# A change to a kernel

A Trainium2 kernel in Tile for eight cores. Each change is traced through the code before it is run; then its result is given, and at the end why.

## The inputs

From the reference program:

~~~python
D_MODEL = 1024
BATCH = 1
SEQ = 1024
DEPTH = 1
SSM_EXPAND = 2
SSM_D_INNER = SSM_EXPAND * D_MODEL
SSM_HEAD_DIM = 64
SSM_HEADS = SSM_D_INNER // SSM_HEAD_DIM
SSM_GROUPS = 8
SSM_STATE = 128
SSM_CONV = 4
SSM_CHUNK = 256
SSM_XBC = SSM_D_INNER + 2 * SSM_GROUPS * SSM_STATE
SC_WIDTH = D_MODEL
SC_CONV = 3
D_IN_PROJ = SSM_D_INNER + SSM_XBC + SSM_HEADS + 4 * SC_WIDTH
SPLIT_Z = SSM_D_INNER
SPLIT_XBC = SPLIT_Z + SSM_XBC
SPLIT_DT = SPLIT_XBC + SSM_HEADS
SPLIT_SCB = SPLIT_DT + SC_WIDTH
SPLIT_SCC = SPLIT_SCB + SC_WIDTH
SPLIT_SCX = SPLIT_SCC + SC_WIDTH
N_BRANCH = 2
DN_ALPHA = (2 * DEPTH) ** 0.25
DN_BETA = (8 * DEPTH) ** -0.25
LN_EPS = 1e-5
RMS_EPS = 1e-5
DT_MIN = 1e-3
DT_MAX = 1e-1
kernel_name = "hybrid_ssd_shortconv_gated_merge"
_drawn_inputs = setup_float32
def setup_float32(seed: int = 0) -> dict:
    key = jax.random.key(0)
    ks = jax.random.split(key, 20)
    f32 = jnp.float32
    nrm = lambda k, shape, sc: jax.random.normal(k, shape, f32) * sc
    u_dt = jax.random.uniform(ks[7], (DEPTH, SSM_HEADS), f32)
    dt0 = jnp.exp(u_dt * (math.log(DT_MAX) - math.log(DT_MIN)) + math.log(DT_MIN))
    dt_bias = dt0 + jnp.log(-jnp.expm1(-dt0))
    return {
        "x": nrm(ks[0], (BATCH, SEQ, D_MODEL), 1.0),
        "c": nrm(ks[1], (BATCH, D_MODEL), 1.0),
        "w_mod": nrm(ks[2], (DEPTH, D_MODEL, 3 * D_MODEL), 0.5 * D_MODEL ** -0.5),
        "b_mod": nrm(ks[3], (DEPTH, 3 * D_MODEL), 0.01),
        "w_in": nrm(ks[4], (DEPTH, D_MODEL, D_IN_PROJ), D_MODEL ** -0.5),
        "conv_ssm_w": nrm(ks[5], (DEPTH, SSM_CONV, SSM_XBC), SSM_CONV ** -0.5),
        "conv_ssm_b": nrm(ks[6], (DEPTH, SSM_XBC), 0.01),
        "dt_bias": dt_bias,
        "a_log": jnp.log(jax.random.uniform(ks[8], (DEPTH, SSM_HEADS), f32, 1.0, 16.0)),
        "d_skip": 1.0 + nrm(ks[9], (DEPTH, SSM_HEADS), 0.1),
        "ssm_norm_w": 1.0 + nrm(ks[10], (DEPTH, SSM_D_INNER), 0.1),
        "conv_sc_w": nrm(ks[11], (DEPTH, SC_CONV, SC_WIDTH), SC_CONV ** -0.5),
        "w_branch_a": nrm(ks[12], (DEPTH, SSM_D_INNER, D_MODEL), DN_BETA * SSM_D_INNER ** -0.5),
        "w_branch_b": nrm(ks[13], (DEPTH, SC_WIDTH, D_MODEL), DN_BETA * SC_WIDTH ** -0.5),
        "w_gate": nrm(ks[14], (DEPTH, D_MODEL, N_BRANCH * D_MODEL), D_MODEL ** -0.5),
        "b_gate": nrm(ks[15], (DEPTH, N_BRANCH * D_MODEL), 0.01),
        "w_out": nrm(ks[16], (DEPTH, D_MODEL, D_MODEL), DN_BETA * D_MODEL ** -0.5),
        "ln_g": 1.0 + nrm(ks[17], (DEPTH, D_MODEL), 0.1),
        "ln_b": nrm(ks[18], (DEPTH, D_MODEL), 0.01),
    }
def setup_float32(seed=0):
    import zlib
    import numpy as np
    out = dict(_drawn_inputs(seed))
    spreads = {}
    factors = {'b_mod': 8.0,
     'conv_ssm_b': 8.0,
     'd_skip': 8.0,
     'ssm_norm_w': 6.386,
     'b_gate': 30.065,
     'ln_b': 5.848}
    for name, (base, spread) in spreads.items():
        noise = np.random.default_rng([zlib.crc32(name.encode()), seed]).standard_normal(out[name].shape)
        drawn = base * np.exp(spread * noise) if base else spread * noise
        out[name] = __import__('jax').numpy.asarray(drawn.astype(out[name].dtype))
    for name, factor in factors.items():
        out[name] = (out[name] * factor).astype(out[name].dtype)
    return out
def setup_inputs():
    return {k: jnp.asarray(v).astype(jnp.bfloat16) for k, v in setup_float32(0).items()}
~~~

## The kernel

This version passes the check below. Lines that stand in the diff are not repeated here, as marked.

~~~python
from concourse import mybir
import concourse.bass as bass
from concourse.libnrt import logical_to_physical_core_id, PhysicalAddress, get_fabric
A = mybir.AluOpType
AF = mybir.ActivationFunctionType
BF = mybir.dt.bfloat16
F32 = mybir.dt.float32
I32 = mybir.dt.int32
AX = mybir.AxisListType
SP = mybir.EngineType.SP
POOL = mybir.EngineType.Pool
ALPHA = 2.0 ** 0.25
ALLC = ("core_a", "core_b", "hbm")
def input_shard_spec():
    return {
        "c": (None, ALLC),
        "w_mod": (None, ALLC, None),
        "dt_bias": (None, ALLC),
        "a_log": (None, ALLC),
        "d_skip": (None, ALLC),
        "ssm_norm_w": (None, ALLC),
        "conv_sc_w": (None, None, ALLC),
    }
def core_address(logical, node):
    return PhysicalAddress.from_phys(
        logical_to_physical_core_id(logical, node, trn_type="TRN2"), node_id=node)
def route_mask(a, b):
    return get_fabric().get_dma_mask(a.rid, int(a.se_id), b.rid, int(b.se_id))
def kernel(tc, ins, outs):
    nc = tc.nc
    groups = [list(range(8))]
    V, S, P, T, SY = nc.vector, nc.scalar, nc.gpsimd, nc.tensor, nc.sync
    def after(a, b, sync=True):
        kind = mybir.DependencyClass.Sync if sync else mybir.DependencyClass.NoSync
        tc.add_manual_dep(a.ins, b.ins.name, mybir.DependencyInfo(kind, mybir.DependencyReason.DATA))
# ... lines 36 to 42 stand in the diff
            return wp.tile(shape, dt, name=name, tag=name, bufs=bufs)
        def ps(tag, shape, dt=F32):
            return pp.tile(shape, dt, name="p_" + tag, tag=tag, bufs={"mm": 3, "tr": 2, "cs": 2, "y": 1}[tag])
        modall = keep("modall", [128, 8, 16], F32)
        gatall = keep("gatall", [128, 8, 8], F32)
        ub = keep("ub", [128, 2, 8, 512])
        uT = [ub[:, h] for h in range(2)]
        yrecv = [keep(f"yrecv{h}", [128, 8, 192]) for h in range(2)]
# ... lines 51 to 57 stand in the diff
            def broadcast(slot, out, src, **kw):
                inc = cc.remote_dma_broadcast_einops(out, src, remote_sem=cc.sems[slot], **kw)
                cc.wait_inc(cc.sems[slot], inc, acquire=[out])
            gather_all = dict(repeat="R p f -> S p R f")
            wmod = wo[:, 0:3, :].rearrange("p a b -> p (a b)")
            xo = keep("xo", [128, 1024])
            ccol = keep("ccol", [128, 1])
# ... lines 65 to 72 stand in the diff
            win_d = ins["w_in"][0].rearrange("(k p) n -> p k n", p=128)
# ... lines 74 to 82 stand in the diff
            ones = keep("ones", [128, 128])
            P.memset(ones[:], 1.0)
            def select(dst, src, op, step=1):
                P.affine_select(out=dst, in_=src, pattern=[[step, 128]], compare_op=op, fill=0.0,
                                base=0, channel_multiplier=-step)
            select(ident[:], ones[:], A.is_equal)
            warm = keep("warm", [128, 1])
            S.activation(warm[:], ones[:, 0:1], AF.Identity)
            mhalf = keep("mhalf", [128, 4], F32)
            P.memset(mhalf[:], -0.5)
            def rsqrt(v, n):
                y = work("rs_y", [128, 4], F32)
                P.tensor_tensor(y[:, 0:n], v, mhalf[:, 0:n], op=A.pow)
                return y[:, 0:n]
            p_mod = ps("cs", [128, 24])
            modv = keep("modv", [128, 24], F32)
            for j in range(16):
# ... lines 100 to 119 stand in the diff
            st = keep("ln_st", [128, 12], F32)
            mv = keep("ln_mv", [128, 2], F32)
            for q in range(2):
                V.bn_stats(st[:, 6 * q:6 * q + 6], xo[:, 512 * q:512 * q + 512])
            V.bn_aggr(mv[:], st[:])
            V.tensor_scalar(mv[:, 1:2], mv[:, 1:2], 1e-5, None, op0=A.add)
            r = rsqrt(mv[:, 1:2], 1)
            xn = keep("xn", [128, 1024])
            for q in range(2):
                V.tensor_scalar(xn[:, 512 * q:512 * q + 512], xo[:, 512 * q:512 * q + 512], mv[:, 0:1], r,
                                op0=A.subtract, op1=A.mult)
# ... lines 131 to 141 stand in the diff
            usend = keep("usend", [128, 2, 8, 64])
            for k in range(8):
                src = pts[k % 2][:, k // 2, :].rearrange("p (h t) -> p h t", h=2)
                if k % 2 == 0:
                    last_u = V.tensor_scalar(usend[:, :, k, :], src, ss_[:, 8 + k:9 + k], ss_[:, k:k + 1],
                                             op0=A.mult, op1=A.add)
                else:
                    last_us = S.activation(usend[:, :, k, :], src, AF.Identity, scale=ss_[:, 8 + k:9 + k],
                                 bias=ss_[:, k:k + 1])
# ... lines 151 to 165 stand in the diff
                SY.dma_start(out=wb[:, 2 * q:2 * q + 2, :], in_=wbd[:, 2 * q:2 * q + 2, :])
            wad = ins["w_branch_a"][0].rearrange("(k p) n -> p k n", p=128)
            for q in range(4):
                SY.dma_start(out=wa_lo[:, 2 * q:2 * q + 2, :], in_=wad[:, 2 * q:2 * q + 2, :])
            lng = keep("lng", [128, 512])
            lnb = keep("lnb", [128, 512])
            for c in range(2):
# ... lines 173 to 204 stand in the diff
                p = ps("mm", [128, 512])
                for k in range(8):
                    T.matmul(p[:], w[:, k, :], uv[h][:, :, k, :], start=k == 0, stop=k == 7)
                return p
            def conv_x(t, h):
                p = proj(wx[t], h)
                if h:
                    P.tensor_copy(raw[t][:, 0:3], raw[t][:, 512:515])
                S.activation(raw[t][:, 3:515], p[:], AF.Copy)
# ... lines 214 to 359 stand in the diff
                    S.activation(ysend[h][:, :, c, :], pt[:, c, :].rearrange("p (s t) -> p s t", t=64),
                                 AF.Copy, scale=nrm[:, c:c + 1])
# ... lines 362 to 394 stand in the diff
            gbc = xn
            for c in range(2):
                pgb = ps("mm", [128, 4, 128])
                for k in range(4):
                    dg = work("dg", [128, 128])
                    V.tensor_scalar(dg[:], ident[:], gat[:, 4 * c + k:4 * c + k + 1], None, op0=A.mult)
                    T.matmul(pgb[:, k, :], ones[:], dg[:], start=True, stop=True)
                S.activation(gbc[:, 512 * c:512 * c + 512], pgb[:].rearrange("p a b -> p (a b)"), AF.Copy,
                             scale=0.5 / ALPHA)
            for k in range(8):
                (V if k < 4 else P).tensor_tensor(wo[:, k, :], wo[:, k, :], gbc[:], op=A.mult)
            pair = keep("pair", [128, 128], F32)
            P.memset(pair[:], 0.0)
# ... lines 408 to 423 stand in the diff
                po = ps("y", [128, 512])
                for c in range(2):
                    T.matmul(po[64 * c:64 * c + 64, :], ident[:, ts], xo[:, 512 * c:512 * c + 512],
                             start=True, stop=False)
                pb = ps("mm", [128, 8, 64])
                for m in range(8):
                    for r in range(8):
                        T.matmul(pb[:, m, :], wb[:, r, 128 * m:128 * m + 128], yr[:, r, 2, :],
                                 start=r == 0, stop=r == 7)
                mb = work("mb", [128, 8, 64])
                V.scalar_tensor_tensor(mb[:], th[:, 8:16, ts], 1.0, pb[:], op0=A.add, op1=A.mult)
                pa = ps("mm", [128, 8, 64])
                for m in range(8):
                    for k in range(16):
                        T.matmul(pa[:, m, :], (wa_lo if k < 8 else wa_hi)[:, k % 8, 128 * m:128 * m + 128], yr[:, k // 2, k % 2, :],
                                 start=k == 0, stop=k == 15)
                ma = work("ma", [128, 8, 64])
                V.scalar_tensor_tensor(ma[:], th[:, 0:8, ts], 1.0, pa[:], op0=A.add, op1=A.mult)
                mx = work("mx", [128, 8, 64])
                V.tensor_tensor(mx[:], ma[:], mb[:], op=A.add)
                for k in range(8):
                    for c in range(2):
# ... lines 446 to 454 stand in the diff
                ms = work("oms", [128, 2], F32)
                V.tensor_copy(ms[:], pst[:])
                var = work("ovar", [128, 1], F32)
# ... lines 458 to 467 stand in the diff
                recv = cg.sems[h]
                for arm in tc.SwitchCoreId([POOL]):
                    node = arm.node_id_4
                    r = arm.logical % 8
                    base = arm.logical - r
                    root = core_address(base, node)
                    cg.remote_dma(fin[h][:, r, :], ot[:], remote_sem=recv, pid=root.pnc, routing_id=root.rid,
                                  dma_engine_mask=route_mask(arm.pa, root))
                    if r == 0:
                        total = sum(bin(route_mask(core_address(base + q, node), root)).count("1")
                                    for q in range(8))
                        cg.wait_inc(recv, total, acquire=[fin[h]])
                od = outs[0][0].rearrange("(h r t) (c f) -> h c t r f", h=2, r=8, c=2)
                for c in range(2):
                    SY.dma_start(out=od[h, c], in_=fin[h][64 * c:64 * c + 64, :, :])
        with tc.collective(replica_groups=groups, shared_outs=fin, sems=2, stream="gather") as cg:
            for h in range(2):
                store(cg, h, merge(h))
~~~

## The check

Each version is built for the chip and then run in the instruction-level simulator with its race detector on. The run must end, and the outputs must be finite and agree with the reference within bounds. A version can fail by a data race, a semaphore race, a deadlock, NaN or inf, wrong values, a read of memory that it has not written, or a refusal by the build. The simulator fills memory that was never written with NaN and refuses most reads of bytes that still belong to an earlier tile. Tile gives a tile its slot at its first write; tiles of one tag take their slots in the order in which the code first writes them, while other ready work may be reordered; a deadlock over slots is found when the kernel is built.

## Change 1, to the kernel above

~~~diff
--- before.py
+++ after.py
@@ -36,7 +36,7 @@
     with tc.sbuf_pool(name="keep", bufs=1) as kp, \
             tc.sbuf_pool(name="work", bufs=2) as wp, \
             tc.psum_pool(name="ps", bufs=1) as pp, \
-            tc.manual_schedule(engines={SP}):
+            tc.manual_schedule():
         def keep(name, shape, dt=BF):
             return kp.tile(shape, dt, name=name)
         def work(name, shape, dt=BF, bufs=2):
@@ -51,7 +51,7 @@
         wa_lo = keep("wa_lo", [128, 8, 1024])
         wa_hi = ub[:].rearrange("p h r f -> p (h r f)").rearrange("p (k n) -> p k n", k=8)
         wo = keep("wo", [128, 8, 1024])
-        win = keep("win", [128, 10240])
+        win = keep("win", [128, 10272])
         fin = [win[:, 4096 * h:4096 * h + 4096].rearrange("p (r f) -> p r f", r=8) for h in range(2)]
         shared = [modall[:], gatall[:]] + uT + [t[:] for t in yrecv]
         with tc.collective(replica_groups=groups, shared_outs=shared, sems=6) as cc:
@@ -65,8 +65,9 @@
             S.dma_start(out=wmod[:, 0:1024], in_=ins["w_mod"][0, :, 0:1024])
             S.dma_start(out=ccol[:], in_=ins["c"].rearrange("o p -> p o"))
             S.dma_start(out=wmod[:, 1024:2048], in_=ins["w_mod"][0, :, 1024:2048])
-            rows2 = keep("rows2", [24, 128])
-            S.dma_start(out=rows2[:], in_=ins["b_mod"][0].rearrange("(k f) -> k f", f=128))
+            rows2 = keep("rows2", [40, 128])
+            S.dma_start(out=rows2[0:24, :], in_=ins["b_mod"][0].rearrange("(k f) -> k f", f=128))
+            S.dma_start(out=rows2[24:40, :], in_=ins["b_gate"][0].rearrange("(k f) -> k f", f=128))
             pid = SY.partition_id()
             for h in range(2):
                 SY.dma_start(out=xo[64 * h:64 * h + 64, :], in_=ins["x"][0, bass.ds(pid * 64 + 512 * h, 64), :])
@@ -74,9 +75,9 @@
             def load_win(off, base, n):
                 t = win[:, off:off + 8 * n].rearrange("p (k n) -> p k n", k=8)
                 return t, SY.dma_start(out=t, in_=win_d[:, :, bass.ds(pid * n + base, n)])
-            w_xs, _ = load_win(0, 2048, 256)
-            w_dt = keep("w_dt", [128, 8, 4])
-            SY.dma_start(out=w_dt[:], in_=win_d[:, :, bass.ds(pid * 4 + 6144, 4)])
+            w_z = win[:, 8192:10272].rearrange("p (k n) -> p k n", k=8)
+            SY.dma_start(out=w_z[:, :, 0:256], in_=win_d[:, :, bass.ds(pid * 256, 256)])
+            SY.dma_start(out=w_z[:, :, 256:260], in_=win_d[:, :, bass.ds(pid * 4 + 6144, 4)])
             ident = keep("ident", [128, 128])
             triu = keep("triu", [128, 128])
             slow = keep("slow", [128, 128])
@@ -100,20 +101,14 @@
                 T.matmul(p_mod[:, j:j + 1], wmod[:, 128 * j:128 * j + 128], ccol[:], start=True, stop=True)
             modv_i = V.tensor_copy(modv[:, 0:16], p_mod[:, 0:16])
             broadcast(0, modall[:], modv[:, 0:16], **gather_all)
-            w_B, ld = load_win(2048, 4096, 128)
-            after(ld, modv_i)
-            rows = keep("rows", [41, 128])
-            cw, cbi = ins["conv_ssm_w"][0], ins["conv_ssm_b"][0]
-            for t in range(2):
-                SY.dma_start(out=rows[4 * t:4 * t + 4, :], in_=cw[:, bass.ds(pid * 256 + 128 * t, 128)])
-            SY.dma_start(out=rows[8:12, :], in_=cw[:, bass.ds(pid * 128 + 2048, 128)])
-            SY.dma_start(out=rows[12:16, :], in_=cw[:, bass.ds(pid * 128 + 3072, 128)])
-            SY.dma_start(out=rows[16:18, :], in_=cbi[bass.ds(pid * 256, 256)].rearrange("(k f) -> k f", f=128))
-            SY.dma_start(out=rows[18:19, :], in_=cbi[bass.ds(pid * 128 + 2048, 128)].unsqueeze(0))
-            SY.dma_start(out=rows[19:20, :], in_=cbi[bass.ds(pid * 128 + 3072, 128)].unsqueeze(0))
-            SY.dma_start(out=rows[20:36, :], in_=ins["b_gate"][0].rearrange("(k f) -> k f", f=128))
-            SY.dma_start(out=rows[36:39, :], in_=ins["conv_sc_w"][0])
-            SY.dma_start(out=rows[39:41, :], in_=ins["ssm_norm_w"][0].rearrange("(k f) -> k f", f=128))
+            wg = keep("wg", [128, 8, 2048])
+            wgd = ins["w_gate"][0].rearrange("(k p) n -> p k n", p=128)
+            def load_wg(q, width=256):
+                return SY.dma_start(out=wg[:, :, width * q:width * q + width],
+                                    in_=wgd[:, :, width * q:width * q + width])
+            after(load_wg(0), modv_i)
+            load_wg(1)
+            w_xs, _ = load_win(0, 2048, 256)
             hv = keep("hv", [128, 12])
             for q, nm in enumerate(("dt_bias", "a_log", "d_skip")):
                 SY.dma_start(out=hv[:, 4 * q:4 * q + 4], in_=ins[nm][0:1, :].broadcast_to([128, 4]))
@@ -131,11 +126,13 @@
             pts = [ps("tr", [128, 4, 128], BF) for _ in range(2)]
             for k in range(8):
                 T.transpose(pts[k % 2][:, k // 2, :], xn[:, 128 * k:128 * k + 128], ident[:])
-            p_r2 = ps("cs", [128, 24], BF)
-            T.transpose(p_r2[:], rows2[:], ident[0:24, 0:24])
-            col2 = keep("col2", [128, 24], F32)
+            p_r2 = ps("cs", [128, 40], BF)
+            T.transpose(p_r2[:], rows2[:], ident[0:40, 0:40])
+            col2 = keep("col2", [128, 40], F32)
             V.tensor_copy(col2[:], p_r2[:])
             V.tensor_scalar(col2[:, 8:16], col2[:, 8:16], 1.0, None, op0=A.add)
+            bgb = keep("bgb", [128, 16])
+            V.tensor_copy(bgb[:], col2[:, 24:40])
             ss_ = keep("ss_", [128, 16], F32)
             V.tensor_reduce(ss_[:], modall[:].rearrange("p r f -> p f r"), axis=AX.X, op=A.add)
             V.tensor_tensor(ss_[:], ss_[:], col2[:, 0:16], op=A.add)
@@ -151,15 +148,25 @@
             for h in range(2):
                 broadcast(1 + h, uT[h], usend[:, h].rearrange("p k t -> p (k t)"), **gather_all)
             uv = [u.rearrange("p r (k t) -> p r k t", t=64) for u in uT]
-            w_C, ld = load_win(3072, 5120, 128)
+            w_B, ld = load_win(2048, 4096, 128)
             after(ld, last_u)
             after(ld, last_us)
-            w_z, _ = load_win(4096, 0, 256)
-            w_sc = [load_win(6144 + 1024 * q, 6176 + 1024 * q, 128)[0] for q in range(4)]
-            wg = keep("wg", [128, 8, 2048])
-            wgd = ins["w_gate"][0].rearrange("(k p) n -> p k n", p=128)
-            for q in range(8):
-                SY.dma_start(out=wg[:, :, 256 * q:256 * q + 256], in_=wgd[:, :, 256 * q:256 * q + 256])
+            rows = keep("rows", [25, 128])
+            cw, cbi = ins["conv_ssm_w"][0], ins["conv_ssm_b"][0]
+            for t in range(2):
+                SY.dma_start(out=rows[4 * t:4 * t + 4, :], in_=cw[:, bass.ds(pid * 256 + 128 * t, 128)])
+            SY.dma_start(out=rows[8:12, :], in_=cw[:, bass.ds(pid * 128 + 2048, 128)])
+            SY.dma_start(out=rows[12:16, :], in_=cw[:, bass.ds(pid * 128 + 3072, 128)])
+            SY.dma_start(out=rows[16:18, :], in_=cbi[bass.ds(pid * 256, 256)].rearrange("(k f) -> k f", f=128))
+            SY.dma_start(out=rows[18:19, :], in_=cbi[bass.ds(pid * 128 + 2048, 128)].unsqueeze(0))
+            SY.dma_start(out=rows[19:20, :], in_=cbi[bass.ds(pid * 128 + 3072, 128)].unsqueeze(0))
+            SY.dma_start(out=rows[20:23, :], in_=ins["conv_sc_w"][0])
+            SY.dma_start(out=rows[23:25, :], in_=ins["ssm_norm_w"][0].rearrange("(k f) -> k f", f=128))
+            w_C, _ = load_win(3072, 5120, 128)
+            w_sc = [load_win(4096 + 1024 * q, 6176 + 1024 * q, 128)[0] for q in range(4)]
+            SY.dma_start(out=wmod[:, 2048:3072], in_=ins["w_mod"][0, :, 2048:3072])
+            for q in range(2, 8):
+                load_wg(q)
             wb = keep("wb", [128, 8, 1024])
             wbd = ins["w_branch_b"][0].rearrange("(k p) n -> p k n", p=128)
             for q in range(4):
@@ -173,32 +180,78 @@
                 cs = slice(512 * c, 512 * c + 512)
                 SY.dma_start(out=lng[64 * c:64 * c + 64, :], in_=ins["ln_g"][0:1, cs].broadcast_to([64, 512]))
                 SY.dma_start(out=lnb[64 * c:64 * c + 64, :], in_=ins["ln_b"][0:1, cs].broadcast_to([64, 512]))
+            th = keep("gth", [128, 16, 128])
+            gate_ps = [None]
+            def gate_tile(m):
+                if m % 4 == 0:
+                    gate_ps[0] = ps("mm", [128, 4, 128])
+                p, q = gate_ps[0], m // 4
+                for k in range(8):
+                    T.matmul(p[:, m % 4, :], wg[:, k, 128 * m:128 * m + 128], usend[:, :, k, :],
+                             start=k == 0, stop=k == 7)
+                if m % 4 == 3:
+                    V.tensor_tensor(p[:], p[:], bgb[:, 4 * q:4 * q + 4].unsqueeze(2).broadcast_to([128, 4, 128]),
+                                    op=A.add)
+                    S.activation(th[:, 4 * q:4 * q + 4, :], p[:], AF.Tanh, scale=0.5)
             select(triu[:], ones[:], A.is_ge)
             select(slow[:], ones[:], A.is_gt, -1)
-            p_rows = ps("cs", [128, 41], BF)
-            T.transpose(p_rows[:], rows[:], ident[0:41, 0:41])
-            col = keep("col", [128, 41], F32)
-            after(V.tensor_copy(col[:], p_rows[:]), last_u, sync=False)
-            scw, nrm = col[:, 36:39], col[:, 39:41]
-            bgb = keep("bgb", [128, 16])
-            V.tensor_copy(bgb[:], col[:, 20:36])
-            cxw = [[col[:, 4 * t + k:4 * t + k + 1] for k in range(4)] for t in range(4)]
-            cxb = [col[:, 16 + t:17 + t] for t in range(4)]
             raw = [keep(f"raw{t}", [128, 515]) for t in range(4)]
             act = [keep(f"act{t}", [128, 1024]) for t in range(4)]
             cx = keep("cx", [128, 1026])
             for t in range(4):
                 P.memset(raw[t][:, 0:3], 0.0)
             P.memset(cx[:, 0:2], 0.0)
+            hvf = keep("hvf", [128, 12], F32)
+            V.tensor_copy(hvf[:], hv[:])
+            ea = keep("ea", [128, 4], F32)
+            S.activation(ea[:], hvf[:, 4:8], AF.Exp)
+            dsk = keep("dsk", [128, 4])
+            V.tensor_copy(dsk[:], hvf[:, 8:12])
+            for m in range(4):
+                gate_tile(m)
+            zg = keep("zg", [128, 8, 256])
+            dtv = keep("dtv", [128, 8, 4], F32)
+            for j in range(8):
+                p = ps("mm", [128, 260])
+                for k in range(8):
+                    for c in range(2):
+                        T.matmul(p[64 * c:64 * c + 64, :], uv[j // 4][:, 2 * (j % 4) + c, k, :], w_z[:, k, :],
+                                 start=k == 0, stop=k == 7)
+                V.tensor_copy(zg[:, j, :], p[:, 0:256])
+                V.tensor_tensor(dtv[:, j, :], p[:, 256:260], hvf[:, 0:4], op=A.add)
+            p_rows = ps("cs", [128, 25], BF)
+            T.transpose(p_rows[:], rows[:], ident[0:25, 0:25])
+            col = keep("col", [128, 25], F32)
+            V.tensor_copy(col[:], p_rows[:])
+            scw, nrm = col[:, 20:23], col[:, 23:25]
+            cxw = [[col[:, 4 * t + k:4 * t + k + 1] for k in range(4)] for t in range(4)]
+            cxb = [col[:, 16 + t:17 + t] for t in range(4)]
+            S.activation(dtv[:], dtv[:], AF.Softplus)
+            am = keep("am", [128, 8, 4])
+            V.scalar_tensor_tensor(am[:], dtv[:], -1.0, ea[:].unsqueeze(1).broadcast_to([128, 8, 4]),
+                                   op0=A.mult, op1=A.mult)
+            dth = keep("dth", [128, 8, 4])
+            V.tensor_copy(dth[:], dtv[:])
+            L = keep("L", [128, 8, 4, 128])
+            edt = keep("edt", [128, 3, 8, 4], F32)
+            tob = keep("tob", [128, 8, 4])
+            def decays():
+                p2 = ps("cs", [128, 3, 8, 4])
+                for q, m in enumerate((triu, ones, slow)):
+                    T.matmul(p2[:, q], m[:], am[:], start=True, stop=True)
+                S.activation(edt[:], p2[:], AF.Exp)
+                V.tensor_copy(tob[:], edt[:, 2])
+            rhs = {}
+            def make_rh(j, eng):
+                rhs[j] = work("rh", [128, 4, 128], bufs=4)
+                eng.tensor_tensor(rhs[j][:], triu[:].unsqueeze(1).broadcast_to([128, 4, 128]),
+                                  am[:, j, :].unsqueeze(2).broadcast_to([128, 4, 128]), op=A.mult)
+            def make_L(j):
+                pseg = ps("cs", [128, 4, 128])
+                T.matmul(pseg[:], slow[:], rhs.pop(j)[:], start=True, stop=True)
+                S.activation(L[:, j], pseg[:], AF.Exp)
             wx = [w_xs[:, :, 0:128], w_xs[:, :, 128:256], w_B, w_C]
-            zg = keep("zg", [128, 8, 256])
             ysend = [keep(f"ysend{h}", [128, 8, 3, 64]) for h in range(2)]
-            silu_gate = []
-            def silu(out, in_):
-                i = S.activation(out, in_, AF.Silu)
-                for g in silu_gate:
-                    after(i, g, sync=False)
-                return i
             def b512(tag="b512", bufs=6):
                 return work(tag, [128, 512], bufs=bufs)
             def proj(w, h):
@@ -214,146 +267,101 @@
                 acc = b512()
                 S.activation(acc[:], p[:], AF.Identity, scale=cxw[t][3], bias=cxb[t])
                 for k in (2, 1, 0):
-                    nxt = b512()
-                    V.scalar_tensor_tensor(nxt[:], raw[t][:, k:k + 512], cxw[t][k], acc[:],
+                    V.scalar_tensor_tensor(acc[:], raw[t][:, k:k + 512], cxw[t][k], acc[:],
                                            op0=A.mult, op1=A.add)
-                    acc = nxt
                 return acc
-            def proj_z(h):
-                for q in range(2):
-                    p = ps("mm", [128, 2, 256])
-                    for i in range(2):
-                        tt = 4 * q + 2 * i
-                        for k in range(8):
-                            for c in range(2):
-                                T.matmul(p[64 * c:64 * c + 64, i, :], uv[h][:, tt + c, k, :], w_z[:, k, :],
-                                         start=k == 0, stop=k == 7)
-                    j = 4 * h + 2 * q
-                    silu(zg[:, j:j + 2, :], p[:])
-            def proj_sc(h):
+            def silu_x(t, h, acc):
+                S.activation(act[t][:, 512 * h:512 * h + 512], acc[:], AF.Silu)
+            def conv_silu_x(t, h):
+                silu_x(t, h, conv_x(t, h))
+            sc = {}
+            def sc_c(h):
+                p = proj(w_sc[1], h)
+                sc["c"] = b512()
+                S.activation(sc["c"][:], p[:], AF.Copy)
+            def sc_x(h):
                 o = 512 * h
-                pc = proj(w_sc[1], h)
-                scc = b512()
-                S.activation(scc[:], pc[:], AF.Copy)
-                px = proj(w_sc[2], h)
-                V.tensor_tensor(cx[:, 2 + o:2 + o + 512], px[:], scc[:], op=A.mult)
-                pg = proj(w_sc[3], h)
-                g1 = b512()
-                silu(g1[:], pg[:])
-                acc = b512()
+                p = proj(w_sc[2], h)
+                V.tensor_tensor(cx[:, 2 + o:2 + o + 512], p[:], sc["c"][:], op=A.mult)
+                acc = sc["v"] = b512()
                 V.tensor_scalar(acc[:], cx[:, o:o + 512], scw[:, 0:1], None, op0=A.mult)
                 for k in range(1, 3):
-                    nxt = b512()
-                    V.scalar_tensor_tensor(nxt[:], cx[:, o + k:o + k + 512], scw[:, k:k + 1], acc[:],
+                    V.scalar_tensor_tensor(acc[:], cx[:, o + k:o + k + 512], scw[:, k:k + 1], acc[:],
                                            op0=A.mult, op1=A.add)
-                    acc = nxt
-                gv = b512()
-                V.tensor_tensor(gv[:], g1[:], acc[:], op=A.mult)
-                pb = proj(w_sc[0], h)
-                V.tensor_tensor(ysend[h][:, :, 2, :], pb[:].rearrange("p (s t) -> p s t", t=64),
-                                gv[:].rearrange("p (s t) -> p s t", t=64), op=A.mult)
-            L = keep("L", [128, 8, 4, 128])
-            def decays():
-                p = ps("cs", [128, 8, 4])
-                for j in range(8):
-                    for k in range(8):
-                        for c in range(2):
-                            T.matmul(p[64 * c:64 * c + 64, j, :], uv[j // 4][:, 2 * (j % 4) + c, k, :], w_dt[:, k, :],
-                                     start=k == 0, stop=k == 7)
-                hvf = keep("hvf", [128, 12], F32)
-                after(V.tensor_copy(hvf[:], hv[:]), last_u, sync=False)
-                dtv = keep("dtv", [128, 8, 4], F32)
-                bc = lambda ap: ap.unsqueeze(1).broadcast_to([128, 8, 4])
-                V.tensor_tensor(dtv[:], p[:], bc(hvf[:, 0:4]), op=A.add)
-                S.activation(dtv[:], dtv[:], AF.Softplus)
-                ea = keep("ea", [128, 4], F32)
-                S.activation(ea[:], hvf[:, 4:8], AF.Exp)
-                am = keep("am", [128, 8, 4])
-                V.scalar_tensor_tensor(am[:], dtv[:], -1.0, bc(ea[:]), op0=A.mult, op1=A.mult)
-                rhs = []
-                for j in range(8):
-                    rh = work("rh", [128, 4, 128], bufs=3)
-                    (P if j in (2, 5, 7) else V).tensor_tensor(
-                        rh[:], triu[:].unsqueeze(1).broadcast_to([128, 4, 128]),
-                        am[:, j, :].unsqueeze(2).broadcast_to([128, 4, 128]), op=A.mult)
-                    pseg = ps("cs", [128, 4, 128])
-                    T.matmul(pseg[:], slow[:], rh[:], start=True, stop=True)
-                    last = S.activation(L[:, j], pseg[:], AF.Exp)
-                    if j == 0:
-                        dth = keep("dth", [128, 8, 4])
-                        V.tensor_copy(dth[:], dtv[:])
-                        dsk = keep("dsk", [128, 4])
-                        V.tensor_copy(dsk[:], hvf[:, 8:12])
-                        p2 = ps("tr", [128, 3, 8, 4])
-                        for q, m in enumerate((triu, ones, slow)):
-                            T.matmul(p2[:, q], m[:], am[:], start=True, stop=True)
-                        edt = keep("edt", [128, 3, 8, 4], F32)
-                        S.activation(edt[:], p2[:], AF.Exp)
-                        tob = keep("tob", [128, 8, 4])
-                        V.tensor_copy(tob[:], edt[:, 2])
-                silu_gate.append(last)
-                return dth, dsk, edt, tob
-            states = [None]
+            def sc_g(h):
+                p = proj(w_sc[3], h)
+                g = b512()
+                S.activation(g[:], p[:], AF.Silu)
+                V.tensor_tensor(sc["v"][:], g[:], sc["v"][:], op=A.mult)
+            def sc_b(h):
+                p = proj(w_sc[0], h)
+                V.tensor_tensor(ysend[h][:, :, 2, :], p[:].rearrange("p (s t) -> p s t", t=64),
+                                sc["v"][:].rearrange("p (s t) -> p s t", t=64), op=A.mult)
+            states = {}
+            prep = {}
             def hb(ap, n=64):
                 return ap.unsqueeze(2).broadcast_to([128, 4, n])
-            def ssd_chunk(j, ybuf, ss, jj):
+            def chunk_in(j):
                 cs = slice(128 * j, 128 * j + 128)
                 ptr = ps("tr", [128, 3, 128], BF)
                 for q, t in enumerate((0, 1, 2)):
                     T.transpose(ptr[:, q, :], act[t][:, cs], ident[:])
+                pcs = ps("cs", [128, 128])
+                T.matmul(pcs[:], act[2][:, cs], act[3][:, cs], start=True, stop=True)
                 xb = work("xb", [128, 3, 128])
                 S.activation(xb[:], ptr[:], AF.Copy)
                 x4 = xb[:, 0:2, :].rearrange("p a (b c) -> p (a b) c", c=64)
+                cbm = work("cbm", [128, 128])
+                V.tensor_tensor(cbm[:], pcs[:], triu[:], op=A.mult)
+                M = work("M", [128, 4, 128])
+                V.tensor_tensor(M[:], L[:, j], cbm[:].unsqueeze(1).broadcast_to([128, 4, 128]), op=A.mult)
                 xdt = work("xdt", [128, 4, 64])
                 V.tensor_tensor(xdt[:], x4, hb(dth[:, j, :]), op=A.mult)
                 xw = work("xw", [128, 4, 64])
                 P.tensor_tensor(xw[:], xdt[:], hb(tob[:, j, :]), op=A.mult)
                 xd = work("xd", [128, 4, 64])
                 P.tensor_tensor(xd[:], x4, hb(dsk[:]), op=A.mult)
-                pcs = ps("cs", [128, 128])
-                T.matmul(pcs[:], act[2][:, cs], act[3][:, cs], start=True, stop=True)
-                cbm = work("cbm", [128, 128])
-                V.tensor_tensor(cbm[:], pcs[:], triu[:], op=A.mult)
-                M = work("M", [128, 4, 128])
-                V.tensor_tensor(M[:], L[:, j], cbm[:].unsqueeze(1).broadcast_to([128, 4, 128]), op=A.mult)
+                prep[j] = xb, xdt, xw, xd, M
+            ybufs = [work("ybuf", [128, 4, 256]) for _ in range(2)]
+            sums = [keep(f"ysum{h}", [128, 4], F32) for h in range(2)]
+            def chunk_out(j):
+                cs = slice(128 * j, 128 * j + 128)
+                xb, xdt, xw, xd, M = prep.pop(j)
                 py = ps("y", [128, 2, 4, 64])
+                if j > 0:
+                    T.matmul(py[:, 1], act[3][:, cs], states[j - 1][:], start=True, stop=True)
+                if j < 7:
+                    psn = ps("cs", [128, 4, 64])
+                    T.matmul(psn[:], xb[:, 2, :], xw[:], start=True, stop=True)
                 for h in range(4):
                     T.matmul(py[:, 0, h, :], M[:, h, :], xdt[:, h, :], start=True, stop=True)
-                y1 = work("y1", [128, 4, 64])
+                if j < 7:
+                    st = states[j] = work("state", [128, 4, 64], bufs=3)
+                    if j > 0:
+                        sd = work("sd", [128, 4, 64], F32, bufs=1)
+                        P.tensor_tensor(sd[:], states[j - 1][:], hb(edt[:, 1, j, :]), op=A.mult)
+                        V.tensor_tensor(st[:], psn[:], sd[:], op=A.add)
+                    else:
+                        V.tensor_copy(st[:], psn[:])
                 if j > 0:
-                    T.matmul(py[:, 1], act[3][:, cs], states[-1][:], start=True, stop=True)
                     y0 = work("y0", [128, 4, 64])
                     V.tensor_tensor(y0[:], py[:, 1], hb(edt[:, 0, j, :]), op=A.mult)
                     P.tensor_tensor(xd[:], y0[:], xd[:], op=A.add)
-                    V.tensor_tensor(y1[:], py[:, 0], xd[:], op=A.add)
-                else:
-                    V.tensor_tensor(y1[:], py[:, 0], xd[:], op=A.add)
-                if j < 7:
-                    psn = ps("cs", [128, 4, 64])
-                    T.matmul(psn[:], xb[:, 2, :], xw[:], start=True, stop=True)
-                    st = work("state", [128, 4, 64], bufs=3)
-                    if j > 0:
-                        sd = work("sd", [128, 4, 64], F32, bufs=1)
-                        P.tensor_tensor(sd[:], states[-1][:], hb(edt[:, 1, j, :]), op=A.mult)
-                        V.tensor_tensor(st[:], psn[:], sd[:], op=A.add)
-                    else:
-                        V.tensor_copy(st[:], psn[:])
-                    states.append(st)
-                V.tensor_tensor(ybuf[:, jj, :], y1[:].rearrange("p a b -> p (a b)"), zg[:, j, :], op=A.mult)
+                y1 = work("y1", [128, 4, 64])
+                V.tensor_tensor(y1[:], py[:, 0], xd[:], op=A.add)
+                yb = ybufs[j // 4][:, j % 4, :]
+                V.tensor_tensor(yb, y1[:].rearrange("p a b -> p (a b)"), zg[:, j, :], op=A.mult)
                 sq = work("sq", [128, 256], bufs=1)
-                S.activation(sq[:], ybuf[:, jj, :], AF.Square, accum_out=ss[:, jj:jj + 1])
-            def ssd(h):
-                ybuf = work("ybuf", [128, 4, 256], bufs=1)
-                ss = work("ss", [128, 4], F32)
-                for jj in range(4):
-                    ssd_chunk(4 * h + jj, ybuf, ss, jj)
+                S.activation(sq[:], yb, AF.Square, accum_out=sums[j // 4][:, j % 4:j % 4 + 1])
+            def half_norm(h):
                 ve = work("ss_e", [128, 4], F32)
-                V.tensor_scalar(ve[:], ss[:], 1.0 / 256, 1e-5, op0=A.mult, op1=A.add)
-                r = rsqrt(ve[:], 4)
+                V.tensor_scalar(ve[:], sums[h][:], 1.0 / 256, 1e-5, op0=A.mult, op1=A.add)
+                return rsqrt(ve[:], 4)
+            def half_out(h, r):
                 pt = ps("tr", [128, 2, 512], BF)
                 for jj in range(4):
                     yn = work("yn", [128, 256])
-                    V.tensor_scalar(yn[:], ybuf[:, jj, :], r[:, jj:jj + 1], None, op0=A.mult)
+                    V.tensor_scalar(yn[:], ybufs[h][:, jj, :], r[:, jj:jj + 1], None, op0=A.mult)
                     for c in range(2):
                         T.transpose(pt[:, c, 128 * jj:128 * jj + 128], yn[:, 128 * c:128 * c + 128], ident[:])
                 for c in range(2):
@@ -362,33 +370,84 @@
             def exchange(h):
                 broadcast(3 + h, yrecv[h][:], ysend[h][:].rearrange("p s c t -> p s (c t)"),
                           rearrange="R P S F -> S P R F")
-            order = (0, 1, 2, 3)
-            dth, dsk, edt, tob = decays()
-            accs = [conv_x(t, 0) for t in order]
-            for t in order:
-                silu(act[t][:, 0:512], accs[t][:])
-            proj_z(0)
-            ssd(0)
-            for t in order:
-                a = conv_x(t, 1)
-                silu(act[t][:, 512:1024], a[:])
-            proj_sc(0)
+            for j, e in enumerate((V, V, P, P)):
+                make_rh(j, e)
+            accs = [conv_x(0, 0)]
+            decays()
+            make_L(0)
+            make_L(1)
+            make_rh(4, V)
+            make_rh(5, V)
+            accs.append(conv_x(1, 0))
+            make_L(2)
+            make_L(3)
+            make_rh(6, P)
+            make_rh(7, P)
+            accs.append(conv_x(2, 0))
+            make_L(4)
+            make_L(5)
+            accs.append(conv_x(3, 0))
+            make_L(6)
+            make_L(7)
+            for t in (2, 3, 0, 1):
+                silu_x(t, 0, accs[t])
+            for q in range(2):
+                S.activation(zg[:, 4 * q:4 * q + 4, :], zg[:, 4 * q:4 * q + 4, :], AF.Silu)
+            conv_silu_x(2, 1)
+            chunk_in(0)
+            gate_tile(4)
+            gate_tile(5)
+            chunk_in(1)
+            conv_silu_x(3, 1)
+            chunk_out(0)
+            gate_tile(6)
+            gate_tile(7)
+            chunk_in(2)
+            conv_silu_x(0, 1)
+            chunk_out(1)
+            gate_tile(8)
+            gate_tile(9)
+            chunk_in(3)
+            conv_silu_x(1, 1)
+            chunk_out(2)
+            gate_tile(10)
+            gate_tile(11)
+            chunk_in(4)
+            sc_c(0)
+            chunk_out(3)
+            r0 = half_norm(0)
+            sc_x(0)
+            chunk_in(5)
+            half_out(0, r0)
+            sc_g(0)
+            chunk_out(4)
+            sc_b(0)
+            chunk_in(6)
+            sc_c(1)
+            chunk_out(5)
             exchange(0)
-            proj_z(1)
-            SY.dma_start(out=wmod[:, 2048:3072], in_=ins["w_mod"][0, :, 2048:3072])
+            sc_x(1)
+            chunk_in(7)
             p_gat = ps("cs", [128, 8])
             for j in range(8):
                 T.matmul(p_gat[:, j:j + 1], wmod[:, 2048 + 128 * j:2176 + 128 * j], ccol[:], start=True, stop=True)
             V.tensor_copy(modv[:, 16:24], p_gat[:])
+            broadcast(5, gatall[:], modv[:, 16:24], **gather_all)
             wod = ins["w_out"][0].rearrange("(k p) n -> p k n", p=128)
             for q in range(4):
                 SY.dma_start(out=wo[:, 2 * q:2 * q + 2, :], in_=wod[:, 2 * q:2 * q + 2, :])
-            proj_sc(1)
+            sc_g(1)
+            chunk_out(6)
+            sc_b(1)
             for q in range(4):
                 SY.dma_start(out=wa_hi[:, 2 * q:2 * q + 2, :], in_=wad[:, 8 + 2 * q:10 + 2 * q, :])
-            ssd(1)
+            gate_tile(12)
+            chunk_out(7)
+            r1 = half_norm(1)
+            for m in (13, 14, 15):
+                gate_tile(m)
+            half_out(1, r1)
             exchange(1)
-            broadcast(5, gatall[:], modv[:, 16:24], **gather_all)
             gat = keep("gat", [128, 8], F32)
             V.tensor_reduce(gat[:], gatall[:].rearrange("p r f -> p f r"), axis=AX.X, op=A.add)
             V.tensor_tensor(gat[:], gat[:], col2[:, 16:24], op=A.add)
@@ -408,16 +467,6 @@
             for base in (0, 64, -64):
                 P.affine_select(out=pair[:], in_=pair[:], pattern=[[1, 128]], compare_op=A.not_equal,
                                 fill=1.0 / 1024, base=base, channel_multiplier=-1)
-            th = keep("gth", [128, 16, 128])
-            for q in range(4):
-                p = ps("mm", [128, 4, 128])
-                for m in range(4):
-                    cq = 128 * (4 * q + m)
-                    for k in range(8):
-                        T.matmul(p[:, m, :], wg[:, k, cq:cq + 128], usend[:, :, k, :], start=k == 0, stop=k == 7)
-                V.tensor_tensor(p[:], p[:], bgb[:, 4 * q:4 * q + 4].unsqueeze(2).broadcast_to([128, 4, 128]),
-                                op=A.add)
-                S.activation(th[:, 4 * q:4 * q + 4, :], p[:], AF.Tanh, scale=0.5)
             def merge(h):
                 ts = slice(64 * h, 64 * h + 64)
                 yr = yrecv[h][:].rearrange("p r (c t) -> p r c t", t=64)
@@ -446,9 +495,9 @@
                         T.matmul(po[64 * c:64 * c + 64, :], mx[:, k, :], wo[:, k, 512 * c:512 * c + 512],
                                  start=False, stop=k == 7)
                 st = work("ost", [128, 2], F32)
-                rr = work("o2", [128, 512], bufs=1)
+                rr = b512()
                 V.tensor_scalar(rr[:], po[:], 1.0, 0.0, op0=A.mult, op1=A.add, accum_out=st[:, 0:1])
-                sq = work("osq", [128, 512], bufs=1)
+                sq = b512()
                 S.activation(sq[:], po[:], AF.Square, accum_out=st[:, 1:2])
                 pst = ps("cs", [128, 2])
                 T.matmul(pst[:], pair[:], st[:], start=True, stop=True)
@@ -458,10 +507,10 @@
                 V.scalar_tensor_tensor(var[:], ms[:, 0:1], ms[:, 0:1], ms[:, 1:2], op0=A.mult, op1=A.subtract)
                 V.tensor_scalar(var[:], var[:], -1.0, 1e-5 / ALPHA ** 2, op0=A.mult, op1=A.add)
                 r = rsqrt(var[:], 1)
-                t2 = work("o3", [128, 512], bufs=1)
+                ot = keep(f"ot{h}", [128, 512])
+                t2 = ot
                 V.tensor_scalar(t2[:], po[:], ms[:, 0:1], r, op0=A.subtract, op1=A.mult)
                 V.tensor_tensor(t2[:], t2[:], lng[:], op=A.mult)
-                ot = keep(f"ot{h}", [128, 512])
                 V.tensor_tensor(ot[:], t2[:], lnb[:], op=A.add)
                 return ot
             def store(cg, h, ot):
~~~

### Trace

**Step 1. The hunks.**
- Scheduling: `manual_schedule(engines={SP})` becomes `manual_schedule()`.
- `win` grows to 10272 columns. `rows2` becomes [40,128] and takes `b_gate`.
- `w_dt` goes; `w_z` is `win[:, 8192:10272]`, 8×260, filled by two DMAs.
- `rows` shrinks to 25 rows and moves later. `wg` blocks 0 and 1 load early.
- `p_r2`/`col2` become 40 wide; `bgb` comes from `col2`.
- Load order is new: w_B, rows, w_C, w_sc at 4096.., the third `wmod` slice, wg 2..7.
- `gate_tile` holds an "mm" bank over four calls. z and dt share one PSUM tile.
- `make_rh` (tag rh, 4 bufs), `make_L`, and `decays` on "cs".
- `acc` is updated in place. `ssd` splits into `chunk_in`/`chunk_out`, with two `ybuf`.
- Work is interleaved, and `broadcast(5)` moves before `exchange(1)`.
- The gate block leaves the end; merge uses `b512` and in-place `ot`.

**Step 2. Layout of `win`.** w_xs is 0..2047, w_B 2048..3071, w_C 3072..4095. `load_win(4096 + 1024 * q, ...)` gives 4096, 5120, 6144, 7168 and ends at 8192. `w_z` takes 8192..10271, which is 8·260 = 2080 columns, and 8192+2080 = 10272 is the tile's width. Its DMAs write columns 0:256 and 256:260 of each k, so every byte the matmul reads is loaded. `fin` still covers 0..8191.

**Step 3. Row indices.** `rows`: 0–7, 8–11, 12–15, 16–17, 18, 19, 20–22, 23–24, 25 in all. `cxw` uses 4t+k ≤ 15, `cxb` 16..19, `scw` 20:23, `nrm` 23:25. `rows2`: 24 rows of `b_mod` and 2048/128 = 16 of `b_gate`, so 24:40 is right for `bgb`; `col2[:, 16:24]` stays the modulation gate. Does the odd transpose width 25 do harm? The Trainium skill's PSUM page says an odd count of 2-byte elements zeroes the half-word after the last one. That is element 25 of this tile's own bank, which is never read.

**Step 4. z and dt.** For j=0 the stationary operands are `uv[0][:, 0 + c, k, :]`, for j=5 `uv[1][:, 2 + c, ...]`, for j=7 ranks 6 and 7. Tokens 512h+64r match chunk 128j. The tile is 260·4 = 1040 bytes, one bank. Two groups are open at once, c=0 on partitions 0–63 and c=1 on 64–127. Would one `start` clear the other's bits? The PSUM page makes the cleared region the bank × quadrants written, and these quadrants are disjoint. `p[:, 256:260]` plus `hvf[:, 0:4]` gives `dtv[:, j, :]`, and `hvf` is copied beforehand. Silu now reads a bfloat16-rounded z: one more rounding, not a different value.

**Step 5. Can program order deadlock on slots?** An in-order stream stalls for ever only if a tile's slot must be freed by something written later. Live counts follow.
- xb, xdt, xw, xd, M (2 each): the order is in0, in1, out0, in2, out1, in3, out2, in4, out3, in5, out4, in6, out5, in7, out6, out7. Two are live at most; `chunk_in(2)` waits on `chunk_out(0)`, already issued.
- rh (4): 0–3 are made, `make_L(0)` and `make_L(1)` consume two, then 4 and 5 are made; after L2 and L3 come 6 and 7.
- state (3): state j is last read in chunk j+1.
- b512 (6): four `accs` live, then freed by `silu_x`; later sc c, v, g make three.
- ybuf (2): both kept, exactly two allocations.
- y (1): out j waits on `y1` of out j-1, earlier on VectorE.

**Step 6. The held "mm" bank.** There are three slots. Gate 4 opens a tile; `conv_silu_x(3, 1)` takes one; gates 6 and 7 close the first, and VectorE and ScalarE release it. Then `conv_silu_x(0, 1)` takes one and gate 8 opens. Even with strict rotation, gate 8 reuses the tile closed after gate 7. Gates 12..15 have no other "mm" tile between them. Does each `start=True` destroy earlier columns? Those groups have stopped, and the page says bits are cleared, not data. VectorE touches the tile only under `if m % 4 == 3`, behind all its matmuls.

**Step 7. "cs", "tr" and `py`.** p_rows, p2, pseg, pcs, psn and p_gat are each read promptly, so none spans two later allocations. Banks total 3+2+2+1 = 8. In `chunk_out`, `py[:, 1]` is written, then `py[:, 0]`; both `y0` and `y1` reads follow in program order, so no reader is placed among writers of that bank. For j=0, `py[:, 1]` is neither written nor read.

**Step 8. Who writes before each read?** `chunk_in(0..3)` needs `act` half 0 and `L`: all four `silu_x` and `make_L(7)` precede. `chunk_in(4)` needs half 1 of `act` 0, 1, 2 and 3: all four `conv_silu_x` calls precede. `act` columns are disjoint between halves. Gates 0–3 need wg columns 0..511, the two early blocks; gates 4–15 use blocks 2–7. `th` gets q=0..3 before merge. `cx[:, 512:514]`, read in `sc_x(1)`, was written in `sc_x(0)`. `sums[0]` has four columns by `chunk_out(3)`, before `half_norm(0)`.

**Step 9. Reused memory.** `wmod[:, 2048:3072]` is `wo[:, 2, :]`; `p_gat` reads it before the `wod` DMAs are written down, and that overlap is a tracked write after read. `wa_hi` aliases `uT`; the last `uv` read is `sc_b(1)`, written before the wa_hi DMAs; later gate tiles read `usend`. In-place `acc`, `sc["v"]` and `ot` use identical access patterns for input and output.

**Step 10. Removed edges and cross-core waits.** The `silu_gate` and `sync=False` edges were ordering preferences; data dependencies remain. Broadcast slots stay 0..5, each used once. Every core sends in a slot before waiting in it, and the order 0, 1, 2, 3, 5, 4 is the same on all cores. `exchange(0)` follows `half_out(0)` and `sc_b(0)`, which complete `ysend[0]`; `broadcast(5)` follows the `modv[:, 16:24]` copy. On SP, wg 0 waits for `modv_i` and w_B for `last_u` and `last_us`; none of those depends on a later load. No cycle appears.

**Step 11. Space and operand rules.** Growth is 64 B in win, 1024 in rh, 2048 in ybuf, small `ysum` tiles; `w_dt`, o2, o3 and osq give back 64 + 3072. GpSimd operands (rh, sd, xd, xw) are all SBUF. Every VectorE op has at most one PSUM input.

**Step 12. Weighing.** No fault was found. The riskiest new access is the gate's PSUM tile held across other work, closed by `if m % 4 == 3` with only one "mm" tile taken between the halves. How `manual_schedule()` without arguments treats the collectives is not visible and is the residual doubt. The forecast is a pass.

Verdict before the run: it passes the check (chance of passing: 86 in 100).

### Result

The version passed the check.

## Why change 1 passed

A near version failed with a data race:

~~~text
concourse.bass_interp.WorkerRaceCondition: Worker process crashed during simulation: 1 (exit code 1), 3 (exit code 1), 4 (exit code 1), 5 (exit code 1), 6 (exit code 1), 7 (exit code 1), 8 (exit code 1)
Worker 1 raised bass_rust.RaceCondition: Multi-core race on gatall_106: prior op issued by core 5, current op issued by core 5 (detected on core 0)
WRITE(gatall_106) without proper synchronization with prior op WRITE(gatall_106) that updates collective_5_88 to 10, but this WRITE only waited on collective_5_88 >= 0.
[cut]
~~~

From that version to this one:

~~~diff
--- before.py
+++ after.py
@@ -449,5 +449,4 @@
             half_out(1, r1)
             exchange(1)
-            broadcast(5, gatall[:], modv[:, 16:24], **gather_all)
             gat = keep("gat", [128, 8], F32)
             V.tensor_reduce(gat[:], gatall[:].rearrange("p r f -> p f r"), axis=AX.X, op=A.add)
~~~

The easiest place to break was the gate broadcast, which moves from after `exchange(1)` to before `sc_g(1)`. The diff deletes one `broadcast(5, gatall[:], modv[:, 16:24], **gather_all)` and adds one, so slot 5 still has exactly one send per core. Each sender adds 2, giving 16, and the `cc.wait_inc(cc.sems[slot], inc, acquire=[out])` of that one call holds the later `V.tensor_reduce(gat[:], gatall[:]...)`.

The near version kept both calls. Each core then pushed its slice of `gatall` twice on `cc.sems[5]`. The message names that pair: two WRITEs of `gatall_106`, both issued by core 5, detected on core 0, the prior one updating `collective_5_88` to 10, the current one having waited only for `>= 0`. `wait_inc` only declares a gain and holds later accesses by its own core. The second push writes into peers' `gatall`, and nothing makes the sender wait for its first push to land there. Deleting the second call leaves one write per slice, so the pair is gone.

The early send is itself fed correctly: `V.tensor_copy(modv[:, 16:24], p_gat[:])` stands directly before it, and `p_gat` reads the `wmod` slice loaded earlier.

The trace in hindsight. The forecast was right. Step 10 decided it: "Broadcast slots stay 0..5, each used once", which the near version's message shows to be the property that matters for slot 5. Step 11's count, "64 B in win, 1024 in rh, 2048 in ybuf", is right; it leaves out `col2`, which gains 64 B a partition, and `col`, which loses 64 B, while `rows2` grows in partitions only. Step 11's "Every VectorE op has at most one PSUM input" holds. The result settles the doubt in step 12 about `manual_schedule()` with collectives, for the simulator only; a chip was not run.

To carry over. When a change moves a remote broadcast earlier, check that the old call is deleted: a second push to the same destination on the same semaphore needs a wait at the sender for its first push to land in the peers, and that push's own `wait_inc` with `acquire=` does not give one.
